# A change to a kernel

A Trainium2 kernel in raw Bass. Each change is traced through the code before it is run; then its result is given, and at the end why.

## The inputs

From the reference program:

~~~python
D_MODEL = 1024
BATCH = 1
SEQ = 256
DEPTH = 2
CHUNK = 64
Q_BLOCK = 128
HEAD_DIM = 64
EPS = 1e-6
NEG_INF = -1e30
A_HEADS = 8
A_KV_HEADS = 2
A_GROUP = A_HEADS // A_KV_HEADS
A_WINDOW = 128
A_WIN_CHUNKS = A_WINDOW // CHUNK
B_HEADS = 8
IDX_HEADS = 8
IDX_DIM = 32
TOPK_MAX = 256
C_HEADS = 8
C_Q_LORA = 384
C_KV_LORA = 256
C_NOPE = 64
C_ROPE = 32
C_V = 64
ROPE_BASE = 10000.0
NUM_BUCKETS = 32
MAX_DISTANCE = 128
N_BRANCH = 3
BRANCH_W = A_HEADS * HEAD_DIM
XA_HEADS = 4
XA_HEAD_DIM = D_MODEL // XA_HEADS
N_MEM = 256
D_FF = 3584
N_EXPERTS = 8
TOP_K_EXPERTS = 2
IN_SPLITS = (A_HEADS * HEAD_DIM, A_KV_HEADS * HEAD_DIM, A_KV_HEADS * HEAD_DIM,
             B_HEADS * HEAD_DIM, HEAD_DIM, HEAD_DIM,
             IDX_HEADS * IDX_DIM, IDX_DIM, IDX_HEADS,
             C_Q_LORA, C_KV_LORA, C_ROPE,
             N_BRANCH * D_MODEL)
IN_COLS = sum(IN_SPLITS)
kernel_name = "chunk_causal_hybrid_gated_mixers_moe"
~~~

The reference program's inputs, by name, type and shape:

~~~text
x: float32 [1, 256, 1024]
mem: float32 [1, 256, 1024]
rel_bias: float32 [32, 16]
norm_mix: float32 [2, 1024]
w_in: float32 [2, 1024, 5448]
sinks: float32 [2, 8]
mla_q_norm: float32 [2, 384]
mla_kv_norm: float32 [2, 256]
mla_w_uq: float32 [2, 384, 768]
mla_w_ukv: float32 [2, 256, 1024]
w_branch: float32 [2, 3, 512, 1024]
w_out: float32 [2, 1024, 1024]
norm_xa: float32 [2, 1024]
norm_mem: float32 [2, 1024]
xa_wq: float32 [2, 1024, 1024]
xa_wkv: float32 [2, 1024, 2048]
xa_wo: float32 [2, 1024, 1024]
norm_ffn: float32 [2, 1024]
ffn_w_gu: float32 [1, 1024, 7168]
ffn_w_down: float32 [1, 3584, 1024]
moe_w_router: float32 [1, 1024, 8]
moe_b_router: float32 [1, 8]
moe_w_gu: float32 [1, 8, 1024, 7168]
moe_w_down: float32 [1, 8, 3584, 1024]
final_norm: float32 [1024]
~~~

## The kernel

This version passes the check below. Parts that the changes do not touch are left out, as marked.

~~~python
from contextlib import ExitStack, contextmanager
import numpy as np
import concourse.bass as bass
from concourse import mybir
F32 = mybir.dt.float32
F32R = mybir.dt.float32r
I32 = mybir.dt.int32
ALU = mybir.AluOpType
ACT = mybir.ActivationFunctionType
AX = mybir.AxisListType
P = 128
S = 256
NT = S // P
D = 1024
KD = D // P
DEPTH = 2
# ... lines 17 to 19 left out
HD = 64
A_H, A_KV = 8, 2
B_H, I_H, I_D, TOPK = 8, 8, 32, 64
C_H, C_NOPE, C_ROPE, C_V, C_QL, C_KVL = 8, 64, 32, 64, 384, 256
C_QK = C_NOPE + C_ROPE
CHUNK = 64
# ... lines 26 to 36 left out
PIECE_SLOTS = 4
PIECE = 1024
UNITS = F // 512 * 6
PIECES = 2 * UNITS
C_IDENT, C_IOTA, C_TRI, C_ONES = 0, 128, 256, 384
# ... lines 42 to 66 left out
class Tally:
    def __init__(self, nc, ctx, known):
        self.nc, self.ctx, self.known = nc, ctx, known
        self.total, self.steps, self.per_trip = {}, {}, {}
# ... lines 71 to 76 left out
        self.total[s] = 0
        self.names[s] = name
        return s
    def mark(self, sem, *step, by=1):
        self.total[sem] += by
        self.last = (self.names[sem], self.total[sem], self.loop)
        if step:
            self.steps[step] = self.last
        return by
    def same(self, *step):
        self.steps[step] = self.last
# ... lines 88 to 96 left out
    def at(self, *step):
        if self.known is None:
            return 1
        name, value, loop = self.known[0][step]
        if loop is None or loop != self.loop:
            return value
        return (self.pair if name in self.by_pair else self.i) * self.known[1][(loop, name)] + value
    @contextmanager
    def perhaps(self):
        after = dict(self.total)
        yield
        self.total = after
# ... lines 109 to 121 left out
        before = dict(self.total)
# ... lines 123 to 133 left out
    def pairs(self, eng, loop, n):
        before = dict(self.total)
# ... lines 136 to 146 left out
class Columns:
    def __init__(self, name, source, rows, col, width, number, unit0, piece0):
        self.name, self.width, self.number = name, width, number
        kt = rows // P
        self.kt = kt
        per_unit = min(kt, RAW // width)
        per_piece = min(per_unit, PIECE // width)
        self.units, self.pieces = [], []
        for k0 in range(0, kt, per_unit):
            ku = min(per_unit, kt - k0)
            self.units.append((source, k0, ku, col, width))
            for q in range(0, ku, per_piece):
                kp = min(per_piece, ku - q)
                self.pieces.append((unit0 + len(self.units) - 1, q * width, k0 + q, kp))
        self.unit0, self.piece0 = unit0, piece0
        self.end = piece0 + len(self.pieces)
def plan(w):
    blocks, units, pieces, order = {}, [], [], []
    segments = []
    number = 0
    def product(l, name, source, rows, col, cols, step=512):
        nonlocal number
        for b, c in enumerate(range(0, cols, step)):
            blk = Columns((l, name, b), source, rows, col + c, min(step, cols - c), number, len(units), len(pieces))
            blocks[(l, name, b)] = blk
            units.extend(blk.units)
            pieces.extend(blk.pieces)
            order.append(blk)
            number += 1
    def loop_segment(l, trips):
        segments.append((len(units), len(pieces), trips))
        for _ in range(UNITS * trips):
            units.append(None)
        for _ in range(PIECES * trips):
            pieces.append(None)
    for l in range(DEPTH):
        w_in = w["w_in"][l]
        product(l, "PA", w_in, D, 0, 768)
# ... lines 185 to 192 stand in the diff
        product(l, "GC", w_in, D, COL_G + 2 * D, D)
        product(l, "YC", w["w_branch"][l, 2], 512, 0, D)
        product(l, "WO", w["w_out"][l], D, 0, D)
        product(l, "XK", w["xa_wkv"][l], D, 0, D)
        product(l, "XQ", w["xa_wq"][l], D, 0, D)
        product(l, "XV", w["xa_wkv"][l], D, D, D)
        product(l, "XO", w["xa_wo"][l], D, 0, D)
# ... lines 200 to 202 left out
BLOCKS = [(c, min(WIDE, F - c)) for c in range(0, F, WIDE)]
# ... lines 204 to 212 left out
    for j, (col, width) in enumerate(BLOCKS):
# ... lines 214 to 219 left out
def trunk(nc, a, out, consts, onehot, known):
    with ExitStack() as ctx:
        tally = Tally(nc, ctx, known)
        mark, same, now, at, previous, final = tally.mark, tally.same, tally.now, tally.at, tally.previous, tally.final
        blocks, units, pieces, order, segments = plan(a)
        room = [nc.sbuf_base if not callable(nc.sbuf_base) else nc.sbuf_base()]
        room[0] = (room[0] + 31) // 32 * 32
        def place(name, shape, dt=F32, offset=None):
            size = int(np.prod(shape[1:])) * 4
            if offset is None:
                offset = room[0]
                room[0] += (size + 31) // 32 * 32
            return nc.alloc_sbuf_tensor_at(name, shape, dt, offset=offset)
        whi = place("whi", [P, PIECE_SLOTS, PIECE], F32R)
        wlo = place("wlo", [P, PIECE_SLOTS, PIECE], F32R)
        hT_hi = place("hT_hi", [P, KD, S], F32R)
        hT_lo = place("hT_lo", [P, KD, S], F32R)
        region = room[0]
# ... lines 238 to 243 left out
        biasB = place("biasB", [P, B_H, S])
# ... lines 245 to 253 left out
        K1 = 1024
# ... lines 255 to 257 left out
        tokC = place("tokC", [P, NT, 672], offset=h_at)
        score = place("score", [P, NT, S], offset=h_at + 5632)
# ... lines 260 to 267 stand in the diff
        pT = {"A": pTA, "B": pTB, "C": pTC}
        cT_hi = place("cT_hi", [P, 5, S], F32R, offset=region + 12 * K1)
        cT_lo = place("cT_lo", [P, 5, S], F32R, offset=region + 17 * K1)
        qCT = place("qCT", [P, C_H, S], offset=region + 22 * K1)
        kCT = place("kCT", [P, C_H, S], offset=region + 30 * K1)
# ... lines 273 to 277 left out
        vC = place("vC", [P, NT, C_H, C_V], offset=region + 43 * K1)
# ... lines 279 to 282 left out
        oT_lo = place("oT_lo", [P, 4, S], F32R, offset=region + 52 * K1 + 512)
# ... lines 284 to 290 stand in the diff
        onehot_sb = place("onehot_sb", [BUCKETS, 384], offset=region)
# ... lines 292 to 342 left out
        bank_full = [sem(f"bank{b}_full") for b in range(8)]
        act_freed = [sem(f"bank{b}_freed_by_act") for b in range(8)]
        dve_freed = [sem(f"bank{b}_freed_by_dve") for b in range(8)]
        freed = (act_freed, dve_freed)
        bias_stored = sem("bias_stored")
        bias_loaded = [sem(f"bias{m}_loaded") for m in "AB"]
# ... lines 349 to 365 left out
        high_ready = sem("high_ready")
        k_rope_ready = sem("k_rope_ready")
        lora_loaded = sem("lora_loaded")
        low_ready = sem("low_ready")
# ... lines 370 to 383 left out
        piece_used = sem("piece_used")
# ... lines 385 to 389 left out
        rope_step = sem("rope_step")
# ... lines 391 to 416 left out
        bank = [ctx.enter_context(nc.psum_tensor(f"bank{b}", [P, 512], F32)) for b in range(8)]
        ident = cst[:, C_IDENT:C_IDENT + P]
        def heads(ap, n):
            return ap.rearrange("p (h k) -> p h k", h=n)
# ... lines 421 to 432 left out
        for blk in order:
# ... lines 434 to 438 left out
        class Splitter:
# ... lines 440 to 456 left out
            def to(self, end):
                while self.next < end:
                    blk = piece_block[self.next]
                    u, off, _, kp = blk.pieces[self.next - blk.piece0]
# ... lines 461 to 467 left out
            def upto(self, l, name, b, k):
                self.to(min(blocks[(l, name, b)].piece0 + k + 2, self.limit(l)))
# ... lines 470 to 474 left out
        for blk in order:
            for p_ in range(blk.piece0, blk.end):
                piece_block[p_] = blk
        def lin_bank(l, name, b, t):
            return 2 * (blocks[(l, name, b)].number % 2) + t
# ... lines 480 to 495 left out
        def pair_banks(t):
            if t == 0:
                return [(4, [0, 2, 4, 6]), (5, [1, 3, 5, 7])]
            return [(4, [0, 2]), (5, [1, 3]), (6, [4, 6]), (7, [5, 7])]
# ... lines 500 to 506 left out
        def prob_jobs(m, t):
# ... lines 508 to 510 left out
            return [(4 + 2 * kt + g, pT[m][kt][:, 4 * g:4 * g + 4, :], heads(bank[4 + 2 * kt + g][:, :], 4))
                    for kt in range(nk // P) for g in range(2)]
        def xprob_bank(t, mt):
            return 4 + 2 * t + mt
        def xpv_bank(hh):
            return 4 + hh
        def TA(l):
            return [(4 + t, qAT[:, :, t * P:(t + 1) * P], heads(bank[4 + t][:, :], 4)) for t in range(NT)] + \
# ... lines 519 to 530 stand in the diff
            return [(tokAB[:, t, 512 + P * g:512 + P * g + P].rearrange("p (n d) -> p n d", n=2), twice(b[:, 64 * g:64 * g + 64], 2), 1.0)
                    for g in range(2)] + [(vA[:, t, :], b[:, 128:256], 1.0)]
        def pb1(b, t):
            return [(tokAB[:, t, 512:640].rearrange("p (n d) -> p n d", n=2), twice(b[:, 0:64], 2), 1.0),
                    (vB[:, t, :], b[:, 64:128], 1.0),
                    (tokAB[:, t, 640:896], b[:, 128:384], 1.0),
# ... lines 537 to 554 stand in the diff
        }
        LAST = {"experts": "experts end", "experts2": "experts2 end"}
# ... lines 557 to 561 left out
        def dense_pe(pe, turn_rest, turn_next):
            def turn_hidden(g, ready):
                for t in range(NT):
                    pe.wait_ge(dve_freed[2 + t], ready[t])
# ... lines 566 to 569 left out
            def piece(p, jobs, half=None, hidden=None):
                pe.wait_ge(high_ready, at("high", p))
# ... lines 572 to 952 left out
        def mixer_dve(dve, sp_, g, meanwhile=lambda n: None, later=lambda: None):
# ... lines 954 to 1114 left out
        def _(sp):
            n = 0
            def straight(l):
                nonlocal n
                while units[n] is not None:
                    src, k0, ku, col, width = units[n]
# ... lines 1121 to 1187 left out
        def _(pool):
# ... lines 1189 to 1218 left out
            def rope(l):
# ... lines 1220 to 1222 left out
                def turn(x1, x2, c, s_, tmp, key):
                    for n, (o, x_, y_) in enumerate(((tmp[0], x1, c), (tmp[1], x2, s_), (tmp[2], x1, s_), (tmp[3], x2, c))):
                        pool.tensor_tensor(o, x_, y_, ALU.mult).then_inc(rope_step, mark(rope_step, l, key, n))
                        pool.wait_ge(rope_step, at(l, key, n))
                    pool.tensor_tensor(x1, tmp[0], tmp[1], ALU.subtract).then_inc(rope_step, mark(rope_step, l, key, 4))
                    pool.wait_ge(rope_step, at(l, key, 4))
                    pool.tensor_tensor(x2, tmp[2], tmp[3], ALU.add).then_inc(rope_step, mark(rope_step, l, key, "done"))
                    pool.wait_ge(rope_step, at(l, key, "done"))
                for t in range(NT):
# ... lines 1232 to 1250 stand in the diff
                    load_gain(0, (l, "mix", "gain"), a["norm_mix"][l])
                    pool.memset(xrows[:, :], 0.0).then_inc(pool_step, mark(pool_step, "no rows"))
                    pool.wait_ge(pool_step, at("no rows"))
                    pool.dma_start(h_rows.ap().rearrange("(e p) d -> p e d", p=P), xrows[:, :].unsqueeze(1).to_broadcast([P, E, D])).then_inc(
# ... lines 1255 to 1257 left out
                pool.dma_start(lora_gain[:, 0:C_QL], a["mla_q_norm"][l].partition_broadcast(P)).then_inc(
                    lora_loaded, mark(lora_loaded, l, "lora_q", by=16))
                pool.dma_start(lora_gain[:, C_QL:], a["mla_kv_norm"][l].partition_broadcast(P)).then_inc(
# ... lines 1261 to 1263 left out
                for t in range(NT):
                    pool.wait_ge(freed[t][lin_bank(l, "PA", 1, t)], at("evac", l, "PA", 1, t))
# ... lines 1266 to 1370 left out
        def _(act):
# ... lines 1372 to 1393 left out
            def evac(l, name, b, t, parts, func=ACT.Copy):
                bk = lin_bank(l, name, b, t)
                act.wait_ge(summed(l, name, b, t), at("lin", l, name, b, t))
                for i, (dst, src, sc) in enumerate(parts(bank[bk])):
                    ins = act.activation(dst, src, func, scale=half_rstd(l, t) if func == ACT.Tanh else
                                         rstd(l, "mix", t) if name in FROM_X else sc)
                    if i == len(parts(bank[bk])) - 1:
                        ins.then_inc(act_freed[bk], mark(act_freed[bk], "evac", l, name, b, t))
            def softmax(l, m, t, n_heads, nk, buf, extra=None, name=None, b0=0):
                st = sstats[:, MIX[m], t]
                act.wait_ge(max_ready, at(l, m, "nmax", t))
                for hh in range(n_heads):
                    act.activation(buf[:, hh, 0:nk], buf[:, hh, 0:nk], ACT.Exp, bias=st[:, 0, hh:hh + 1],
                                              accum_out=st[:, 1, hh:hh + 1]).then_inc(
# ... lines 1408 to 1412 left out
            def normalise(l, m, t, buf):
                st = sstats[:, MIX[m], t]
                act.wait_ge(inverse_ready, at(l, m, "inverse", t))
# ... lines 1416 to 1421 stand in the diff
                        act.wait_ge(bank_full[b], at(l, key, i))
                        act.activation(dst, src, ACT.Copy).then_inc(act_freed[b], mark(act_freed[b], l, key, i, "out"))
            def probs_out(l, m, t):
                if t and m != "A":
                    act.wait_ge(bank_full[PV_BANK[t - 1]], at(l, m, "pv", t - 1))
                take_out(l, (m, "pT", t), prob_jobs(m, t))
            def weighed_high(l, m, t):
                act.wait_ge(bank_full[PV_BANK[t]], at(l, m, "pv", t))
                if t == 0 and m != "A":
                    act.wait_ge(piece_used, at("lin", l, "YA" if m == "B" else "YB", 1, 1))
                act.activation(oT_hi[:, :, t * P:(t + 1) * P], heads(bank[PV_BANK[t]][:, :], 4), ACT.Copy).then_inc(
                    high_copied, mark(high_copied, l, m, "oT_hi", t))
            def turned_part_high(l, name, b, hi):
                for u in range(2):
                    bk = lin_bank(l, name, b, u)
                    act.wait_ge(summed(l, name, b, u), at("lin", l, name, b, u))
                    act.activation(hi[:, 4 * b + 2 * u:4 * b + 2 * u + 2, :], heads(bank[bk][:, :], 2), ACT.Copy).then_inc(
# ... lines 1439 to 1479 left out
            for l in range(DEPTH):
# ... lines 1481 to 1535 left out
                c0, _ = cols(l, "lora")
                for t in range(NT):
                    act.wait_ge(freed[t][lin_bank(l, "PC", 1, t)], at("evac", l, "PC", 1, t))
                    act.wait_ge(freed[t][lin_bank(l, "PC", 0, t)], at("evac", l, "PC", 0, t))
# ... lines 1540 to 1549 left out
                for t in range(NT):
                    for q, kts in enumerate((4, 1)):
# ... lines 1552 to 1568 stand in the diff
                softmax(l, "B", 1, 8, S, smB[1], name="GB")
                probs_out(l, "B", 0)
                sp_.upto(l, "GB", 1, 0)
                normalise(l, "B", 1, smB[1])
                weighed_high(l, "B", 0)
# ... lines 1574 to 1700 left out
        def _(pe):
            def linear(l, name, b, hi, lo, *turned, first=0, last=None, ahead_of_low=None):
                blk = blocks[(l, name, b)]
# ... lines 1704 to 1747 left out
            def linear_turned(l, name, b, hi, lo, *turned, first=0, last=None):
                blk = blocks[(l, name, b)]
# ... lines 1750 to 1764 left out
                for n_, (u_, off, k0, kp) in list(enumerate(blk.pieces))[first:last]:
                    p = blk.piece0 + n_
                    pe.wait_ge(high_ready, at("high", p))
                    if turned == ("memT",):
                        pe.wait_ge(high_copied, at("hi", l, "memT", k0 + kp - 1))
                    for t in range(NT):
                        if turned and turned != ("memT",) and k0 % 4 == 0:
                            pe.wait_ge(high_copied, at("hi", l, *turned, t, k0 // 4))
                    products(p, k0, kp, whi, hi)
                    if turned == ("memT",):
                        pe.wait_ge(mem_low, at("lo", l, "memT", k0 + kp - 1))
                    for t in range(NT):
                        if turned and turned != ("memT",) and k0 % 4 == 0:
                            pe.wait_ge(dve_freed[4 + 2 * t + k0 // 4], at("lo", l, *turned, t, k0 // 4))
                    products(p, k0, kp, whi, lo)
                    pe.wait_ge(low_ready, at("low", p))
# ... lines 1781 to 1786 stand in the diff
                    ins = pe.transpose(bank[b][0:rows, col:col + P], src, ident)
                ins.then_inc(bank_full[b], mark(bank_full[b], *key))
# ... lines 1789 to 1806 left out
            def band_scores(l):
                for t in range(NT):
                    for b, _ in band_banks(t):
                        fill(pe, b, "dve")
                    for i in range(4):
                        for par in range(2):
                            rows = slice(64 * par, 64 * par + 64)
                            for c in range(2):
                                q0, k0 = t * P + CHUNK * c, t * CHUNK * (1 + c)
# ... lines 1816 to 1819 left out
            def turn_probs(l, m, t, buf):
                for i, (b, _, _) in enumerate(prob_jobs(m, t)):
                    kt, g = i // 2, i % 2
# ... lines 1823 to 1874 left out
            for l in range(DEPTH):
# ... lines 1876 to 1910 left out
                for i in range(4):
                    pe.wait_ge(freed[i % 2][4 + i], at(l, "TB", i, "out"))
# ... lines 1913 to 1922 left out
                for t in range(NT):
                    pe.wait_ge(norm_ready, at(l, "lora", "h", t))
                    turn([(tokC[:, t, j * P:(j + 1) * P], P, j * P) for j in range(4)], 4 + 2 * t, "dve", l, "TC", t, 0)
                    turn([(tokC[:, t, 512:640], P, 0)], 5 + 2 * t, "dve", l, "TC", t, 1)
                linear(l, "GA", 1, hT_hi, hT_lo, first=2)
# ... lines 1928 to 1937 stand in the diff
                for t in range(NT):
                    pe.wait_ge(dve_freed[PV_BANK[t]], at(l, "A", "oT", t))
                linear(l, "YA", 0, oT_hi, oT_lo, last=1)
# ... lines 1941 to 1963 stand in the diff
                linear(l, "GB", 0, hT_hi, hT_lo, first=3)
                pairs = [(par, 0, 4) for par in range(2)]
                v_of = lambda kt, par, h0: vB[:, kt, :]
                turn_probs(l, "B", 0, smB[0])
                linear(l, "GB", 1, hT_hi, hT_lo, last=1)
                weigh(l, "B", 0, v_of, pairs)
# ... lines 1970 to 1974 left out
                for t in range(NT):
                    pe.wait_ge(dve_freed[PV_BANK[t]], at(l, "B", "oT", t))
# ... lines 1977 to 2009 left out
                for t in range(NT):
                    for half in range(2):
                        b = 4 + 2 * t + half
                        fill(pe, b, "dve")
                        for i in range(2):
                            hh = 2 * half + i
# ... lines 2016 to 2115 left out
        def _(dve):
# ... lines 2117 to 2157 left out
            def evac(l, name, b, t, parts):
                bk = lin_bank(l, name, b, t)
                dve.wait_ge(summed(l, name, b, t), at("lin", l, name, b, t))
                ps = parts(bank[bk])
                for i, (dst, src, sc) in enumerate(ps):
                    if name in FROM_X or name == "XV":
                        ins = dve.tensor_scalar(dst, src, rstd(l, "mix", t) if name in FROM_X else sc, None, ALU.mult)
                    else:
                        ins = dve.tensor_copy(dst, src)
                    if i == len(ps) - 1:
                        ins.then_inc(dve_freed[bk], mark(dve_freed[bk], "evac", l, name, b, t))
# ... lines 2169 to 2193 left out
            def scaled_scores(l, m, t, heads_of, buf, bias, scale):
                nk = keys_of(m, t)
                for b, hs in heads_of:
                    dve.wait_ge(bank_full[b], at(l, m, "S", t, b))
                    step = hs[1] - hs[0]
                    n = len(hs)
                    if step == 2:
                        dst = buf[:, :, 0:nk].rearrange("p (g two) k -> p two g k", two=2)[:, hs[0] % 2, hs[0] // 2:hs[0] // 2 + n]
                    else:
                        dst = buf[:, hs[0]:hs[0] + n, 0:nk]
                    src = heads(bank[b][:, 0:n * nk], n)
                    if bias is None:
                        ins = dve.tensor_scalar(dst, src, scale, None, ALU.mult)
                    else:
                        table = bias[:, :, t * P:(t + 1) * P] if m == "A" else bias
                        bv = table[:, :, nk - 1::-1].rearrange("p (g two) k -> p two g k", two=2)[:, hs[0] % 2, hs[0] // 2:hs[0] // 2 + n]
                        ins = dve.scalar_tensor_tensor(dst, src, scale, bv, ALU.mult, ALU.add)
                    ins.then_inc(dve_freed[b], mark(dve_freed[b], l, m, "scaled", t, b))
                dve.wait_ge(dve_freed[heads_of[-1][0]], at(l, m, "scaled", t, heads_of[-1][0]))
# ... lines 2213 to 2234 left out
            def normalise(l, m, t, buf):
# ... lines 2236 to 2238 left out
                dve.tensor_tensor(v, v, sstats[:, MIX[m], t, 3, 0:4].unsqueeze(2).to_broadcast([P, 4, keys_of(m, t)]), ALU.mult).then_inc(
                    probs_by_dve, mark(probs_by_dve, l, m, "P by dve", t))
            def add_mask(l, t):
                v = smB[t][:, :, 0:NK[t]]
                dve.wait_ge(mask_ready, at(l, "topk", t))
# ... lines 2244 to 2249 stand in the diff
                        dve.wait_ge(bank_full[b], at(l, key, i))
                        dve.tensor_copy(dst, src).then_inc(dve_freed[b], mark(dve_freed[b], l, key, i, "out"))
            def probs_out(l, m, t):
                if t and m != "A":
                    dve.wait_ge(bank_full[PV_BANK[t - 1]], at(l, m, "pv", t - 1))
                take_out(l, (m, "pT", t), prob_jobs(m, t))
# ... lines 2256 to 2258 left out
            def weighed_low(l, m, t):
# ... lines 2260 to 2262 left out
                dve.tensor_tensor(oT_lo[:, :, ts], heads(bank[b][:, :], 4), oT_hi[:, :, ts].bitcast(F32), ALU.subtract).then_inc(
# ... lines 2264 to 2308 left out
            def topk(l, t, first, last):
                sc = score[:, t, 0:NK[t]]
                for r in range(first, last):
                    dve.max(top8[:, :], sc).then_inc(vector_step, mark(vector_step))
                    dve.wait_ge(vector_step, tally.total[vector_step])
                    dve.match_replace(sc, top8[:, :], sc, TAKEN).then_inc(vector_step, mark(vector_step))
                    dve.wait_ge(vector_step, tally.total[vector_step])
                if last == TOPK // 8:
                    dve.tensor_scalar(sc, sc, 0.5 * TAKEN, NEG, ALU.is_gt, ALU.mult).then_inc(
                        mask_ready, mark(mask_ready, l, "topk", t))
            dve.memset(warm[:, :], 1.0).then_inc(warm_ready, mark(warm_ready, "warm"))
            for l in range(DEPTH):
# ... lines 2321 to 2396 left out
                topk(l, 0, 4, 7)
                sp_.upto(l, "GA", 1, 2)
                topk(l, 0, 7, 8)
                for t in range(NT):
                    for q, kts in enumerate((4, 1)):
                        transposed_low((l, "TC", t, q), cT_hi, cT_lo, 4 * q, t, 4 + 2 * t + q, kts)
# ... lines 2403 to 2433 stand in the diff
                sp_.upto(l, "GB", 0, 2)
                normalise(l, "B", 0, smB[0])
                masked_max(l, "B", 1, 8, S, smB[1])
                masked_line(l, 0)
                scaled_scores(l, "C", 1, line_banks(1), smC[1], None, C_QK ** -0.5)
# ... lines 2439 to 2562 left out
                c0, _ = cols(l, "ffn")
# ... lines 2564 to 2619 left out
def build(fresh, shapes):
    known = None
    for _ in range(2):
# ... lines 2623 to 2626 left out
        onehot = nc.dram_tensor("in_onehot", [BUCKETS, 384], F32, kind="ExternalInput").ap()
        out = nc.dram_tensor("out", [1, S, D], F32, kind="ExternalOutput").ap()
# ... lines 2629 to 2640 stand in the diff
    arrays.update({f"in_{n}": np.ascontiguousarray(laid[n]) for n in LAID})
    r = run_bass_kernel_spmd(nc, [arrays], core_ids=[0])
    return r.results[0]["out"]
~~~

## The check

Each version is built for the chip and then run in the instruction-level simulator with its race detector on. The run must end, and the outputs must be finite and agree with the reference within bounds. A version can fail by a data race, a semaphore race, a deadlock, NaN or inf, wrong values, a read of memory that it has not written, or a refusal by the build. The simulator fills memory that was never written with NaN and refuses most reads of bytes that still belong to an earlier tile.

## Change 1, to the kernel above

~~~diff
--- before.py
+++ after.py
@@ -185,8 +185,10 @@
         product(l, "PB", w_in, D, COL_B, 936)
         product(l, "PC", w_in, D, COL_C, 672, 336)
         product(l, "GA", w_in, D, COL_G, D)
-        product(l, "UQ", w["mla_w_uq"][l], C_QL, 0, C_H * C_QK)
-        product(l, "UKV", w["mla_w_ukv"][l], C_KVL, 0, C_H * (C_NOPE + C_V))
+        product(l, "UQ", w["mla_w_uq"][l], C_QL, 0, C_H * C_QK, C_H * C_QK)
+        number += 1
+        product(l, "UKV", w["mla_w_ukv"][l], C_KVL, 0, C_H * (C_NOPE + C_V), C_H * (C_NOPE + C_V))
+        number += 1
         product(l, "YA", w["w_branch"][l, 0], 512, 0, D)
         product(l, "GB", w_in, D, COL_G + D, D)
         product(l, "YB", w["w_branch"][l, 1], 512, 0, D)
@@ -260,8 +262,8 @@
         smA = [place("smA0", [P, 8, P], offset=region), place("smA1", [P, 8, P], offset=region + 4 * K1)]
         smB = [place("smB0", [P, 8, P], offset=h_at), place("smB1", [P, 8, S], offset=region + 12 * K1)]
         smC = [place("smC0", [P, 8, P], offset=region), place("smC1", [P, 8, S], offset=region + 4 * K1)]
-        qC = place("qC", [P, NT, C_H, C_QK], offset=region)
-        kC = place("kC", [P, NT, C_H, C_QK], offset=region + 6 * K1)
+        qR = place("qR", [P, NT, C_H, 64], offset=region)
+        kR = place("kR", [P, NT, 2, 64], offset=region + 11 * K1)
         pTA = [place(f"pTA{i}", [P, 8, P], offset=region + (12 + 4 * i) * K1) for i in range(2)]
         pTB = [place("pTB0", [P, 8, P], offset=region + 38 * K1), place("pTB1", [P, 8, P], offset=h_at)]
         pTC = [place(f"pTC{i}", [P, 8, P], offset=region + (12 + 4 * i) * K1) for i in range(2)]
@@ -284,7 +286,7 @@
         merged = place("merged", [P, NT, D], offset=region + 56 * K1 + 512)
         gate = place("gate", [P, NT, D], offset=region + 64 * K1 + 512)
         gain = [place(f"gain{i}", [P, D], offset=region + 64 * K1 + 512 + 4 * K1 * i) for i in range(2)]
-        rope_tmp = place("rope_tmp", [P, 4, C_H * 16], offset=region + 28 * K1)
+        rope_tmp = place("rope_tmp", [P, 4, C_H * 16], offset=region + 9 * K1)
         bias_vec = place("bias_vec", [16, 384], offset=region + 4 * K1)
         y_out = place("y_out", [P, NT, D], offset=biasA_at)
         y_junk = place("y_junk", [P, NT, D], offset=biasA_at + 8 * K1)
@@ -519,12 +521,16 @@
                 [(6, kAT[:, :, :], heads(bank[6][:, :], 2))]
         def TB(l):
             return [(4 + i, (qBT, kiT)[i % 2][:, :, i // 2 * P:(i // 2 + 1) * P], heads(bank[4 + i][:, :], 4)) for i in range(4)]
-        def TK(l):
-            return [(4 + i, kCT[0:C_QK, 4 * (i % 2):4 * (i % 2) + 4, i // 2 * P:(i // 2 + 1) * P], heads(bank[4 + i][0:C_QK, :], 4))
-                    for i in range(4)]
-        def TQ(l):
-            return [(4 + i, qCT[0:C_QK, 4 * (i % 2):4 * (i % 2) + 4, i // 2 * P:(i // 2 + 1) * P], heads(bank[4 + i][0:C_QK, :], 4))
-                    for i in range(4)]
+        KR_BANK, QR_BANK = 4, (5, 6)
+        def nope_bank(l, name, u):
+            return lin_bank(l, name, 0, u)
+        def rows_bank(l, name, t):
+            return 2 * ((blocks[(l, name, 0)].number + 1) % 2) + t
+        def nope_jobs(b, u, tile):
+            v = heads(b[:, :], 2)
+            return [(tile[0:64, 4 * u:4 * u + 4:2, :], v[0:64]), (tile[64:P, 4 * u + 1:4 * u + 4:2, :], v[64:P])]
+        def rope_job(b, t):
+            return qR[:, t, :, 0:C_ROPE], heads(b[:, t * 256:(t + 1) * 256], C_H)
         def twice(ap, n):
             return ap.unsqueeze(1).to_broadcast([P, n, ap.shape[1]])
         def pa1(b, t):
@@ -537,18 +543,14 @@
                     (tokAB[:, t, 896:1024].rearrange("p (n d) -> p n d", n=4), twice(b[:, 384:416], 4), 1.0),
                     (iw[:, t, :], b[:, 416:424], 1.0)]
         BOTH_DVE = ("YA", "YB", "YC", "WO", "XO", "XV")
-        def uq_dst(t, b):
-            return qC[:, t].rearrange("p h d -> p (h d)")[:, 512 * b:512 + 256 * b]
-        def ukv(bb, t, b):
-            v = heads(bb[:, :], 4)
-            return [(kC[:, t, 4 * b:4 * b + 4, 0:C_NOPE], v[:, :, 0:C_NOPE], 1.0), (vC[:, t, 4 * b:4 * b + 4, :], v[:, :, C_NOPE:], 1.0)]
         J = F // 512
-        def fill(pe, b, reader):
+        def fill(pe, b, *readers):
             if tally.total[b, "act"]:
                 pe.wait_ge(act_freed[b], now(act_freed[b], tally.total[b, "act"]))
             if tally.total[b, "dve"]:
                 pe.wait_ge(dve_freed[b], now(dve_freed[b], tally.total[b, "dve"]))
-            tally.total[b, reader] += 1
+            for reader in readers:
+                tally.total[b, reader] += 1
         MIXERS = {
             "experts": (1, segments[1][0], segments[1][1], E, 0),
             "experts2": (1, segments[1][0] + UNITS * E, segments[1][1] + PIECES * E, E, 1),
@@ -1232,19 +1234,21 @@
                     pool.wait_ge(freed[t][lin_bank(l, "PC", 1, t)], at("evac", l, "PC", 1, t))
                 tmp = [rope_tmp[:, i, 0:32].rearrange("p (t r) -> p t r", t=NT) for i in range(4)]
                 turn(tokC[:, :, 640:656], tokC[:, :, 656:672], cos, sin, tmp, "kr")
-                for t in range(NT):
-                    pool.wait_ge(freed[t][lin_bank(l, "UQ", 1, t)], at("evac", l, "UQ", 1, t))
-                    pool.wait_ge(freed[t][lin_bank(l, "UQ", 0, t)], at("evac", l, "UQ", 0, t))
-                for t in range(NT):
-                    pool.tensor_copy(kC[:, t, :, C_NOPE:C_QK],
-                                                tokC[:, t, 640:672].unsqueeze(1).to_broadcast([P, C_H, C_ROPE])).then_inc(
+                pool.memset(kR[:, :, :, C_ROPE:64], 0.0).then_inc(rope_step, mark(rope_step, l, "krope zero"))
+                for t in range(NT):
+                    pool.tensor_copy(kR[:, t, :, 0:C_ROPE],
+                                                tokC[:, t, 640:672].unsqueeze(1).to_broadcast([P, 2, C_ROPE])).then_inc(
                                                     k_rope_ready, mark(k_rope_ready, l, "krope", t))
                     pool.wait_ge(k_rope_ready, at(l, "krope", t))
+                pool.wait_ge(piece_used, at("lin", l, "UQ", "rope"))
+                pool.memset(qR[:, :, :, C_ROPE:64], 0.0).then_inc(rope_step, mark(rope_step, l, "qrope zero"))
+                pool.wait_ge(act_freed[rows_bank(l, "UQ", 0)], at("evac", l, "UQ", "rope", 0))
+                pool.wait_ge(dve_freed[rows_bank(l, "UQ", 0)], at("evac", l, "UQ", "rope", 1))
                 for t in range(NT):
                     tmp = [rope_tmp[:, i, :].rearrange("p (h r) -> p h r", h=C_H) for i in range(4)]
                     c = cos[:, t].unsqueeze(1).to_broadcast([P, C_H, 16])
                     s_ = sin[:, t].unsqueeze(1).to_broadcast([P, C_H, 16])
-                    turn(qC[:, t, :, 64:80], qC[:, t, :, 80:96], c, s_, tmp, f"qrope{t}")
+                    turn(qR[:, t, :, 0:16], qR[:, t, :, 16:32], c, s_, tmp, f"qrope{t}")
             for l in range(DEPTH):
                 if l:
                     pool.wait_ge(norm_ready, at(l - 1, "ffn", "h", 1, 1))
@@ -1416,6 +1420,29 @@
                 for hh in range(4, 8):
                     act.activation(buf[:, hh, 0:keys_of(m, t)], buf[:, hh, 0:keys_of(m, t)], ACT.Copy, scale=st[:, 3, hh:hh + 1]).then_inc(
                         probs_by_act, mark(probs_by_act, l, m, "P by act", t))
+            def nope_out(l, name, tile):
+                b = nope_bank(l, name, 0)
+                act.wait_ge(bank_full[b], at("lin", l, name, "nope", 0))
+                jobs = nope_jobs(bank[b], 0, tile)
+                act.activation(jobs[0][0], jobs[0][1], ACT.Copy)
+                act.activation(jobs[1][0], jobs[1][1], ACT.Copy).then_inc(act_freed[b], mark(act_freed[b], "evac", l, name, "nope", 0))
+            def rope_out(l):
+                b = rows_bank(l, "UQ", 0)
+                act.wait_ge(piece_used, at("lin", l, "UQ", "rope"))
+                act.activation(*rope_job(bank[b], 0), ACT.Copy).then_inc(act_freed[b], mark(act_freed[b], "evac", l, "UQ", "rope", 0))
+            def values_out(l):
+                b = rows_bank(l, "UKV", 0)
+                act.wait_ge(bank_full[b], at("lin", l, "UKV", "v", 0))
+                act.activation(vC[:, 0], heads(bank[b][:, :], C_H), ACT.Copy).then_inc(act_freed[b], mark(act_freed[b], "evac", l, "UKV", "v", 0))
+            def key_ropes_out(l):
+                act.wait_ge(bank_full[KR_BANK], at(l, "TKR"))
+                act.activation(kCT[0:64, 1::2, :], bank[KR_BANK][0:64, 0:S].unsqueeze(1).to_broadcast([64, 4, S]), ACT.Copy).then_inc(
+                    act_freed[KR_BANK], mark(act_freed[KR_BANK], l, "TKR", "out", 0))
+            def query_ropes_out(l):
+                for t, b in enumerate(QR_BANK):
+                    act.wait_ge(bank_full[b], at(l, "TQR", t))
+                    act.activation(qCT[0:64, 1::2, t * P:(t + 1) * P], heads(bank[b][0:64, :], 4), ACT.Copy).then_inc(
+                        act_freed[b], mark(act_freed[b], l, "TQR", t, "out", 0))
             def take_out(l, key, jobs):
                 for i, (b, dst, src) in enumerate(jobs):
                     if i % 2 == 0:
@@ -1552,17 +1579,18 @@
                         transposed_high((l, "TC", t, q), cT_hi, 4 * q, t, 4 + 2 * t + q, kts)
                 sp_.upto(l, "UQ", 0, 0)
                 gates(l, "GA", 1)
+                sp_.upto(l, "UKV", 0, -1)
+                nope_out(l, "UQ", qCT)
                 sp_.upto(l, "UKV", 0, 0)
-                for b in range(2):
-                    evac(l, "UQ", b, 0, lambda bb: [(uq_dst(0, b), bb[:, 0:512 - 256 * b], 1.0)])
+                rope_out(l)
                 sp_.upto(l, "YA", 0, 0)
-                for b in range(2):
-                    evac(l, "UKV", b, 0, lambda bb: ukv(bb, 0, b))
+                nope_out(l, "UKV", kCT)
+                values_out(l)
                 sp_.upto(l, "YA", 1, 0)
                 sp_.upto(l, "GB", 0, 0)
-                take_out(l, "TK", TK(l))
+                key_ropes_out(l)
                 softmax(l, "B", 0, 8, P, smB[0])
-                take_out(l, "TQ", TQ(l))
+                query_ropes_out(l)
                 sp_.upto(l, "GB", 0, 1)
                 sp_.upto(l, "GB", 0, 2)
                 normalise(l, "B", 0, smB[0])
@@ -1781,6 +1809,58 @@
                     products(p, k0, kp, wlo, hi).then_inc(piece_used, mark(piece_used, "used", p))
                 if last in (None, len(blk.pieces)):
                     same("lin", l, name, b, 1)
+            def nope_products(l, name, first_kt, n_):
+                blk = blocks[(l, name, 0)]
+                u_, off, k0, kp = blk.pieces[n_]
+                p = blk.piece0 + n_
+                for n, (side, x_, ready, key) in enumerate(((whi, cT_hi, high_ready, "high"), (whi, cT_lo, None, None), (wlo, cT_hi, low_ready, "low"))):
+                    if ready is not None:
+                        pe.wait_ge(ready, at(key, p))
+                    for u in range(2):
+                        for i in range(2):
+                            c = 256 * u + 128 * i
+                            ins = pe.matmul(bank[nope_bank(l, name, u)][:, i * S:(i + 1) * S], side[:, p % PIECE_SLOTS, c:c + P], x_[:, first_kt + k0, :],
+                                            start=n == 0 and k0 == 0 and i == 0, stop=n == 2 and k0 == blk.kt - 1 and i == 1)
+                        if n == 2 and k0 == blk.kt - 1:
+                            b = nope_bank(l, name, u)
+                            ins.then_inc(bank_full[b], mark(bank_full[b], "lin", l, name, "nope", u))
+            def queries_c(l):
+                blk = blocks[(l, "UQ", 0)]
+                for u in range(2):
+                    fill(pe, nope_bank(l, "UQ", u), ("act", "dve")[u])
+                for n_ in range(3):
+                    nope_products(l, "UQ", 0, n_)
+                b = rows_bank(l, "UQ", 0)
+                fill(pe, b, "act", "dve")
+                for k in range(3):
+                    p = blk.piece0 + k
+                    for n, (side, x_) in enumerate(((whi, cT_hi), (whi, cT_lo), (wlo, cT_hi))):
+                        ropes = side[:, p % PIECE_SLOTS, C_H * C_NOPE:blk.width]
+                        for t in range(NT):
+                            ins = pe.matmul(bank[b][:, t * 256:(t + 1) * 256], x_[:, k, t * P:(t + 1) * P], ropes,
+                                            start=n == 0 and k == 0 and t == 0, stop=n == 2 and k == 2 and t == 1)
+                    ins.then_inc(piece_used, mark(piece_used, "used", p))
+                same("lin", l, "UQ", "rope")
+            def keys_values_c(l):
+                blk = blocks[(l, "UKV", 0)]
+                for u in range(2):
+                    fill(pe, nope_bank(l, "UKV", u), ("act", "dve")[u])
+                for n_ in range(2):
+                    nope_products(l, "UKV", 3, n_)
+                for t in range(NT):
+                    fill(pe, rows_bank(l, "UKV", t), ("act", "dve")[t])
+                for k in range(2):
+                    p = blk.piece0 + k
+                    for n, (side, x_) in enumerate(((whi, cT_hi), (whi, cT_lo), (wlo, cT_hi))):
+                        values = side[:, p % PIECE_SLOTS, C_H * C_NOPE:blk.width]
+                        for t in range(NT):
+                            b = rows_bank(l, "UKV", t)
+                            ins = pe.matmul(bank[b][:, 0:512], x_[:, 3 + k, t * P:(t + 1) * P], values,
+                                            start=n == 0 and k == 0, stop=n == 2 and k == 1)
+                            if n == 2 and k == 1 and t == 0:
+                                ins.then_inc(bank_full[b], mark(bank_full[b], "lin", l, "UKV", "v", 0))
+                    ins.then_inc(piece_used, mark(piece_used, "used", p))
+                same("lin", l, "UKV", "v", 1)
             def turn(jobs, b, by, *key):
                 fill(pe, b, by)
                 for src, rows, col in jobs:
@@ -1928,10 +2008,8 @@
                 for t in range(NT):
                     for q in range(2):
                         pe.wait_ge(dve_freed[4 + 2 * t + q], at("lo", l, "TC", t, q))
-                linear(l, "UQ", 0, cT_hi, cT_lo)
-                linear(l, "UQ", 1, cT_hi, cT_lo)
-                linear(l, "UKV", 0, cT_hi[:, 3:5], cT_lo[:, 3:5])
-                linear(l, "UKV", 1, cT_hi[:, 3:5], cT_lo[:, 3:5])
+                queries_c(l)
+                keys_values_c(l)
                 q_of = lambda hh: qBT[64 * (hh % 2):64 * (hh % 2) + 64, hh // 2]
                 k_of = lambda hh: kBT[64 * (hh % 2):64 * (hh % 2) + 64]
                 scores(l, "B", 0, pair_banks(0), q_of, k_of)
@@ -1941,23 +2019,33 @@
                 scores(l, "B", 1, pair_banks(1), q_of, k_of)
                 linear(l, "YA", 0, oT_hi, oT_lo, first=1)
                 linear(l, "YA", 1, oT_hi, oT_lo, last=1)
+                pe.wait_ge(rope_step, at(l, "krope zero"))
                 for t in range(NT):
                     pe.wait_ge(k_rope_ready, at(l, "krope", t))
-                    for b in range(2):
-                        pe.wait_ge(freed[t][lin_bank(l, "UKV", b, t)], at("evac", l, "UKV", b, t))
-                for i, (b, _, _) in enumerate(TK(l)):
-                    turn([(kC[:, i // 2, 4 * (i % 2) + j, :], C_QK, j * P) for j in range(4)], b, ("act", "dve")[i % 2], l, "TK", i)
+                fill(pe, KR_BANK, "act", "dve")
+                for t in range(NT):
+                    ins = pe.transpose(bank[KR_BANK][:, t * P:(t + 1) * P], kR[:, t].rearrange("p n r -> p (n r)"), ident)
+                ins.then_inc(bank_full[KR_BANK], mark(bank_full[KR_BANK], l, "TKR"))
                 linear(l, "YA", 1, oT_hi, oT_lo, first=1)
                 linear(l, "GB", 0, hT_hi, hT_lo, last=1)
                 pe.wait_ge(rope_step, at(l, "qrope1", "done"))
-                for i, (b, _, _) in enumerate(TQ(l)):
-                    turn([(qC[:, i // 2, 4 * (i % 2) + j, :], C_QK, j * P) for j in range(4)], b, ("act", "dve")[i % 2], l, "TQ", i)
+                for t, b in enumerate(QR_BANK):
+                    fill(pe, b, "act", "dve")
+                    pairs = qR[:, t].rearrange("p (i n) r -> p i (n r)", n=2)
+                    for i in range(4):
+                        ins = pe.transpose(bank[b][:, i * P:(i + 1) * P], pairs[:, i], ident)
+                    ins.then_inc(bank_full[b], mark(bank_full[b], l, "TQR", t))
                 linear(l, "GB", 0, hT_hi, hT_lo, first=1, last=2)
-                q_of = lambda hh: qCT[0:C_QK, hh]
-                k_of = lambda hh: kCT[0:C_QK, hh]
-                for i in range(4):
-                    pe.wait_ge(freed[i % 2][4 + i], at(l, "TK", i, "out"))
-                    pe.wait_ge(freed[i % 2][4 + i], at(l, "TQ", i, "out"))
+                rows_of = lambda hh: slice(0, P if hh % 2 else C_QK)
+                q_of = lambda hh: qCT[rows_of(hh), hh]
+                k_of = lambda hh: kCT[rows_of(hh), hh]
+                for name in ("UQ", "UKV"):
+                    for u in range(2):
+                        pe.wait_ge(freed[u][nope_bank(l, name, u)], at("evac", l, name, "nope", u))
+                for e in range(2):
+                    pe.wait_ge(freed[e][KR_BANK], at(l, "TKR", "out", e))
+                    for t, b in enumerate(QR_BANK):
+                        pe.wait_ge(freed[e][b], at(l, "TQR", t, "out", e))
                 scores(l, "C", 0, line_banks(0), q_of, k_of)
                 linear(l, "GB", 0, hT_hi, hT_lo, first=2, last=3)
                 scores(l, "C", 1, line_banks(1), q_of, k_of)
@@ -2244,6 +2332,29 @@
                 dve.tensor_tensor(v, v, score[:, t, 0:NK[t]].unsqueeze(1).to_broadcast([P, 8, NK[t]]), ALU.add).then_inc(
                     masked, mark(masked, l, "masked", t))
                 dve.wait_ge(masked, at(l, "masked", t))
+            def nope_out(l, name, tile):
+                b = nope_bank(l, name, 1)
+                dve.wait_ge(bank_full[b], at("lin", l, name, "nope", 1))
+                jobs = nope_jobs(bank[b], 1, tile)
+                dve.tensor_copy(*jobs[0])
+                dve.tensor_copy(*jobs[1]).then_inc(dve_freed[b], mark(dve_freed[b], "evac", l, name, "nope", 1))
+            def rope_out(l):
+                b = rows_bank(l, "UQ", 0)
+                dve.wait_ge(piece_used, at("lin", l, "UQ", "rope"))
+                dve.tensor_copy(*rope_job(bank[b], 1)).then_inc(dve_freed[b], mark(dve_freed[b], "evac", l, "UQ", "rope", 1))
+            def values_out(l):
+                b = rows_bank(l, "UKV", 1)
+                dve.wait_ge(piece_used, at("lin", l, "UKV", "v", 1))
+                dve.tensor_copy(vC[:, 1], heads(bank[b][:, :], C_H)).then_inc(dve_freed[b], mark(dve_freed[b], "evac", l, "UKV", "v", 1))
+            def key_ropes_out(l):
+                dve.wait_ge(bank_full[KR_BANK], at(l, "TKR"))
+                dve.tensor_copy(kCT[64:C_QK, 0::2, :], bank[KR_BANK][64:C_QK, 0:S].unsqueeze(1).to_broadcast([C_ROPE, 4, S])).then_inc(
+                    dve_freed[KR_BANK], mark(dve_freed[KR_BANK], l, "TKR", "out", 1))
+            def query_ropes_out(l):
+                for t, b in enumerate(QR_BANK):
+                    dve.wait_ge(bank_full[b], at(l, "TQR", t))
+                    dve.tensor_copy(qCT[64:C_QK, 0::2, t * P:(t + 1) * P], heads(bank[b][64:C_QK, :], 4)).then_inc(
+                        dve_freed[b], mark(dve_freed[b], l, "TQR", t, "out", 1))
             def take_out(l, key, jobs):
                 for i, (b, dst, src) in enumerate(jobs):
                     if i % 2 == 1:
@@ -2403,31 +2514,31 @@
                 sp_.upto(l, "UQ", 0, 0)
                 topk(l, 1, 0, 4)
                 sp_.upto(l, "UQ", 0, 1)
-                for b in range(2):
-                    evac(l, "UQ", b, 1, lambda bb: [(uq_dst(1, b), bb[:, 0:512 - 256 * b], 1.0)])
-                    sp_.upto(l, "UKV", 0, b - 1)
+                nope_out(l, "UQ", qCT)
+                sp_.upto(l, "UKV", 0, -1)
+                rope_out(l)
+                sp_.upto(l, "UKV", 0, 0)
+                topk(l, 1, 4, 6)
+                nope_out(l, "UKV", kCT)
                 sp_.upto(l, "YA", 0, 0)
-                topk(l, 1, 4, 6)
-                for b in range(2):
-                    evac(l, "UKV", b, 1, lambda bb: ukv(bb, 1, b))
-                    if b == 0:
-                        for t in range(NT):
-                            dve.wait_ge(k_rope_ready, at(l, "krope", t))
-                        dve.wait_ge(bias_loaded[1], at("bias", 1))
-                        scaled_scores(l, "B", 0, pair_banks(0), smB[0], biasB, HD ** -0.5)
-                        topk(l, 1, 6, 8)
+                values_out(l)
+                for t in range(NT):
+                    dve.wait_ge(k_rope_ready, at(l, "krope", t))
+                dve.wait_ge(bias_loaded[1], at("bias", 1))
+                scaled_scores(l, "B", 0, pair_banks(0), smB[0], biasB, HD ** -0.5)
+                topk(l, 1, 6, 8)
                 sp_.upto(l, "YA", 1, 0)
                 scaled_scores(l, "B", 1, pair_banks(1), smB[1], biasB, HD ** -0.5)
                 for t in range(NT):
                     merge(l, "YA", 0, t, True)
                 sp_.upto(l, "GB", 0, -1)
-                take_out(l, "TK", TK(l))
+                key_ropes_out(l)
                 sp_.upto(l, "GB", 0, 0)
                 add_mask(l, 0)
                 masked_max(l, "B", 0, 8, P, smB[0])
                 for t in range(NT):
                     merge(l, "YA", 1, t, True)
-                take_out(l, "TQ", TQ(l))
+                query_ropes_out(l)
                 sp_.upto(l, "GB", 0, 1)
                 add_mask(l, 1)
                 scaled_scores(l, "C", 0, line_banks(0), smC[0], None, C_QK ** -0.5)
@@ -2629,12 +2740,20 @@
         tally = trunk(nc, a, out, consts, onehot, known)
         known = (tally.steps, tally.per_trip, tally.length)
     return nc
+def turned_columns(inputs):
+    q = np.asarray(inputs["mla_w_uq"]).reshape(DEPTH, C_QL, C_H, C_QK)
+    kv = np.asarray(inputs["mla_w_ukv"]).reshape(DEPTH, C_KVL, C_H, C_NOPE + C_V)
+    swapped = [h + 1 - 2 * (h % 2) for h in range(C_H)]
+    q = np.concatenate([q[..., :C_NOPE].reshape(DEPTH, C_QL, -1), q[:, :, swapped, C_NOPE:].reshape(DEPTH, C_QL, -1)], 2)
+    kv = np.concatenate([kv[..., :C_NOPE].reshape(DEPTH, C_KVL, -1), kv[..., C_NOPE:].reshape(DEPTH, C_KVL, -1)], 2)
+    return np.ascontiguousarray(q), np.ascontiguousarray(kv)
 def kernel(**inputs):
     import concourse.bacc as bacc
     from concourse.bass_utils import run_bass_kernel_spmd
     arrays = {f"in_{n}": np.ascontiguousarray(inputs[n]) for n in _INS}
     nc = build(lambda: bacc.Bacc("TRN2", target_bir_lowering=False, num_devices=1), {n: list(arrays[f"in_{n}"].shape) for n in _INS})
     arrays["in_consts"], arrays["in_onehot"] = constants()
+    arrays["in_mla_w_uq"], arrays["in_mla_w_ukv"] = turned_columns(inputs)
     laid = {"memT": arrays["in_mem"][0].T.reshape(KD, P, MEM).transpose(1, 0, 2),
             "xT": arrays["in_x"][0].T.reshape(KD, P, S).transpose(1, 0, 2),
             "cols": np.stack([arrays["in_norm_mix"][0], np.asarray(inputs["norm_mem"])[0], np.asarray(inputs["norm_mem"])[1], arrays["in_norm_ffn"][1]]).reshape(4, KD, P).transpose(2, 0, 1)}
~~~

### Trace

1. Hunks in order.
- plan: UQ becomes one block of width 768, UKV one of width 1024, each followed by `number += 1`; touches `lin_bank` parity and pieces.
- `qC`/`kC` become `qR` [P,2,8,64] at region and `kR` [P,2,2,64] at region+11K.
- `rope_tmp` moves from 28K to 9K.
- `TK`/`TQ` give way to `KR_BANK`=4, `QR_BANK`=(5,6), `nope_bank`, `rows_bank`, `nope_jobs`, `rope_job`.
- `fill` takes several readers.
- Pool rope: memsets of `kR`/`qR` pads, new waits on `piece_used`, `act_freed`, `dve_freed`.
- ACT: `nope_out`, `rope_out`, `values_out`, `key_ropes_out`, `query_ropes_out`, and their calls.
- PE: `nope_products`, `queries_c`, `keys_values_c`, and their calls; transposes into banks 4, 5, 6; `rows_of`.
- DVE: the same five helpers and their calls.
- Host: `turned_columns` reorders the weight columns.

2. Bank numbers. Layer 0 blocks: PA 0,1; PB 2,3; PC 4,5; GA 6,7; UQ 8 (9 skipped); UKV 10 (11 skipped); YA 12. Later parity equals the old one. `nope_bank(UQ,u)` = 2·(8%2)+u = 0,1. `rows_bank(UQ,0)` = 2·(9%2)+0 = 2. UKV nope uses 0,1 and values use 2,3. Pieces: UQ has kt=3 and `PIECE // 768` = 1, so 3 pieces; UKV has kt=2, so 2 pieces. These fit `PIECE_SLOTS` = 4.

3. Who reads bank 2 after the UQ rope matmuls? PE writes `bank[b][:, t * 256:(t + 1) * 256]` for t=0,1, then `same("lin", l, "UQ", "rope")` names the `piece_used` increment of k=2. ACT `rope_out`: `act.wait_ge(piece_used, at("lin", l, "UQ", "rope"))`, then reads `rope_job(bank[b], 0)`, columns 0:256, all 128 partitions. DVE `rope_out`: `dve.wait_ge(piece_used, at("lin", l, "UQ", "rope"))`, then reads `rope_job(bank[b], 1)`, columns 256:512, all 128 partitions. It is one bank and all four quadrants, released by one semaphore value.

4. Does anything order those two reads? ACT runs `nope_out(l,"UQ")`, `sp_.upto(l,"UKV",0,0)`, `rope_out`. DVE runs `nope_out`, `sp_.upto(l,"UKV",0,-1)`, `rope_out`. Neither `rope_out` waits on `act_freed[2]` or `dve_freed[2]`. The Splitter body is left out. `upto(UKV,0,0)` goes to piece0+2 = through the second UKV piece, global UQ0+4, slot 0 and slot 3 reuse. DVE splits those pieces only after its own `rope_out`, so an ACT wait on DVE's later split work is possible only through unseen lines. On the printed lines the reads are unordered.

5. Is an unordered ACT read beside a DVE read a fault? The Trainium skill, "PSUM — Partial Sum Buffer", states that two different engines touching one bank × quadrant at once raise `PSUM_COLLISION`, ScalarE-read with VectorE-read included, and also when their columns are disjoint. The removed code avoided this: `evac(l,"UQ",b,0)` on ACT read `lin_bank(...,0)` and DVE read `lin_bank(...,1)`, and `take_out` split banks by `i % 2`. The change introduces a bank conflict on bank 2.

6. The other shared banks. Bank 4: ACT reads `[0:64, 0:S]` (quadrants 0,1), DVE reads `[64:C_QK]` = 64:96 (quadrant 2). Banks 5,6 split the same way. The same page says different quadrants of one bank run clean, so these close on quadrant disjointness. Nope banks have one reader each (`("act","dve")[u]`), as do the value banks 2 (ACT) and 3 (DVE).

7. Accumulation flags. In `nope_products`, `start` is set only at n=0, k0=0, i=0 per bank; the i=1 columns 256:512 find their bits cleared and overwrite, then accumulate. The rope group starts only at t=0, with t=1 on disjoint columns. This is the single-`first_mm` idiom with disjoint columns. Values use one group per bank. No wrong sum arises here.

8. PE reuse of banks. `fill(pe, 2, "act", "dve")` counts both readers; `fill(pe, rows_bank(UKV,0), "act")` then waits for both `act_freed[2]` and `dve_freed[2]`, each incremented once by `rope_out`. The UKV nope fill waits for `nope_out(UQ)` on banks 0 and 1. `fill` closes write-after-read on these.

9. Slots and hang. `piece_used` for UQ pieces now rises only in the rope loop, after all three nope passes. ACT's `upto(UKV,0,-1)` before `nope_out` needs up to piece UQ0+3, a fourth slot, free after GA pieces. `upto(UKV,0,0)` needs slot of UQ0, freed by rope k=0, which after the nope passes needs bank 2 free from GA1 evacuation. No cycle forms on the printed lines.

10. SBUF placement. `qR`: 2·8·64·4 = 4096·... = 4096 B per t-pair sum 1024 floats = 4 KiB, region 0–4K. `rope_tmp`: 512 floats = 2 KiB at 9–11K. `kR`: 256 floats = 1 KiB at 11–12K, ending at `cT_hi` (12K). The `qR` pad memset waits on the UQ rope step, as the old `qC` writes did through `summed`. `kR` and `rope_tmp` are written earlier, after the PC evacuation waits; the tensors that hold 9–12K at that time are placed in lines left out. `qCT` (22–30K) is now written at UQ time, and `kCT` (30–38K) at UKV time; its earlier occupants are likewise left out. The old `rope_tmp` at 28K would have overlapped `qCT`, and the move removes that.

11. Pool neighbours. `memset(kR[..., 32:64])` and the copy into `kR[..., 0:32]` touch disjoint bytes. PE waits `rope_step` at "krope zero". The "qrope zero" memset is followed by `turn`, whose first product increments `rope_step` with the memset not awaited; Pool then waits for the value counting both, which needs both increments. The "krope zero" value likewise needs that memset's increment.

12. Coverage and values. Even head: rows 0:64 nope, 64:96 rope, read as `slice(0,96)`. Odd head: rows 64:128 nope, 0:32 rope, 32:64 zeros, read as 0:128. For pair i the transpose puts slot 2i in rows 0:64 and slot 2i+1 in rows 64:128; `swapped` puts head 2i+1 in slot 2i and head 2i in slot 2i+1. ACT sends rows 0:64 to odd heads and DVE rows 64:96 to even heads, which matches. Every read row is written before the waits on "nope", "TKR", "TQR". `vC` waits for PE's C weighing are in lines left out; DVE and ACT later signals follow them in queue order. Shapes agree: `qCT[0:64,1::2,128 cols]` against `heads(...,4)` = [64,4,128].

13. Weighing. Layout, flags and counts hold. The first fault on printed lines is bank 2: ACT and DVE `rope_out` released by the same `piece_used` value, reading the same bank and quadrants with no wait between them. The unseen SBUF overlaps rank below it. The forecast is a PSUM bank conflict in layer 0.

Verdict before the run: it fails with a data race (chance of passing: 17 in 100).

### Result

The version failed with a data race.

~~~text
PsumBankConflict: PSUM bank conflict (core 0): Activation READ(bank2) and the earlier DVE READ(bank2) both use PSUM bank 2, partitions 0-31, and nothing orders them: the earlier instruction is DVE instruction #137 and engine Activation is only synchronized with DVE instructions through #133.
Prior Instruction I-14151 : DVE TensorCopy wait:S[piece_used]>=31 out=[dt.float32@qR_77_set+512:[[1024, 128], [64, 8], [1, 32]]] in=[dt.float32@bank2_set+256:[[512, 128], [1, 256]]]  update:S[bank2_freed_by_dve]++1
Current Instruction I-1966 : ACT Activation wait:S[piece_used]>=31 out=[dt.float32@qR_77_set:[[1024, 128], [64, 8], [1, 32]]] in=[dt.float32@bank2_set:[[512, 128], [1, 256]], 0, 1, 0] func=ActivationFunctionType.Copy  update:S[bank2_freed_by_act]++1
~~~

## Trying a fix

Steps 3 to 5 found this: Activation's `rope_out` read and DVE instruction #137, also `rope_out`, share bank 2 under `piece_used` 31. Activation is synchronised only through #133. It must also await DVE's increment of `dve_freed`; that DVE copy needs nothing that Activation does afterwards.

~~~diff
--- before.py
+++ after.py
@@ -1430,4 +1430,5 @@
                 b = rows_bank(l, "UQ", 0)
                 act.wait_ge(piece_used, at("lin", l, "UQ", "rope"))
+                act.wait_ge(dve_freed[b], at("evac", l, "UQ", "rope", 1))
                 act.activation(*rope_job(bank[b], 0), ACT.Copy).then_inc(act_freed[b], mark(act_freed[b], "evac", l, "UQ", "rope", 0))
             def values_out(l):
~~~

The wait puts Activation's read of bank 2 after DVE's completed read in both layers. No cycle appears: before its `rope_out`, DVE splits only up to the first UKV piece, which Activation has already prepared. No semaphore count changes, and PE still waits for both readers. The remaining risk is a fault hidden so far: the early writes of `qCT` and `kCT` over tensors placed in left-out lines. The other shared banks split by quadrant. Chance of passing: 77 in 100.

The patched version passed the check.

The pass confirms that ordering ACT's `rope_out` behind DVE's closes the conflict on bank 2, and that nothing later fails; the patched version was not run on a chip. The patch cures the fault and gives up the overlap of the two reads. The forecast's "already prepared" leans on the left-out Splitter. Instead, the t=1 product could go to `rows_bank(l, "UQ", 1)`, bank 3, with one reader per bank; it would then need its own `fill` and its own `start`, which the code sets only at `t == 0`.

## Why change 1 failed

The rule comes from the Trainium skill, "PSUM — Partial Sum Buffer": two engines on one bank × quadrant at once collide, read against read and at disjoint columns included. Before the change each engine's `evac` read its own `lin_bank(l, name, b, t)`.

A chip would be harmed whenever the two reads overlap: by that page the run ends with status 1004 and colliding readers mostly get wrong data (not run).

The trace in hindsight. The forecast was right; steps 3 and 5 decided it.

Step 4 has the slots right: the third UQ piece brings `piece_used` to 31, which puts the UQ pieces at 28 to 30, so the UKV pieces are 31 and 32 and take slots 3 and 0 by `p % PIECE_SLOTS`. It is false in "DVE splits those pieces only after its own `rope_out`": DVE's `sp_.upto(l, "UKV", 0, -1)` covers the first UKV piece before `rope_out`, and only the second comes after.

Step 4 rested on the left-out Splitter; the message shows no ordering came from it. Steps 9, 10 and 12 leaned on left-out lines. The Pool memsets of step 11 and the SBUF placements of step 10 remain in the patched version, where the checker raised nothing.

To carry over. When a change packs two results into one PSUM bank and hands them to ScalarE and VectorE, check that the two reads lie in different banks or 32-partition quadrants, or that one waits on the other. Disjoint columns and read-only access do not separate them.
